# A change to a kernel

A Trainium2 kernel in raw Bass. Each change is traced through the code before it is run; then its result is given, and at the end why.

## The inputs

From the reference program:

~~~python
D_MODEL = 2048
BATCH = 1
SEQ = 256
DEPTH = 1
GLA_HEADS = 4
GLA_DK = D_MODEL // 16
GLA_DV = D_MODEL // 8
GLA_GATE_RANK = 16
GLA_GATE_TAU = 16.0
GLA_CHUNK = 64
CONV_WIDTH = 4
NSA_HEADS = 8
NSA_KV_HEADS = 2
NSA_GROUP = NSA_HEADS // NSA_KV_HEADS
NSA_HEAD_DIM = 128
CMP_BLOCK = 32
CMP_STRIDE = 16
CMP_HIDDEN = 128
SEL_BLOCK = 64
SEL_TOPK = 16
WINDOW = 512
Q_BLOCK = 128
D_FF = -(-8 * D_MODEL // (3 * 256)) * 256
EPS = 1e-6
NEG = -1e30
GLA_QK = GLA_HEADS * GLA_DK
GLA_VW = GLA_HEADS * GLA_DV
GLA_QKV = 2 * GLA_QK + GLA_VW
NSA_QW = NSA_HEADS * NSA_HEAD_DIM
NSA_KVW = NSA_KV_HEADS * NSA_HEAD_DIM
MIX_WIDTH = GLA_VW + NSA_QW
PROJ_SIZES = (GLA_QKV, GLA_GATE_RANK, GLA_VW, NSA_QW, NSA_KVW, NSA_KVW, NSA_KVW, NSA_KVW, NSA_KVW, NSA_KVW, 3 * NSA_HEADS)
PROJ_WIDTH = sum(PROJ_SIZES)
DEPTH_2 = 2
GRID_W = 64
CTX_LEN = 256
HEAD_DIM = 128
HALF_DIM = HEAD_DIM // 2
AXIS_FREQS = HEAD_DIM // 4
ROPE_THETA = 10000.0
N_HEADS_A = 8
N_KV_A = 2
N_HEADS_B = 8
N_KV_B = 2
def setup_inputs(seed=0):
    out = dict(first_inputs(seed))
    for name, value in second_inputs(seed + 1).items():
        if name != "x":
            out[name + "_2"] = value
    return out
def setup_inputs(seed=0):
    import zlib
    import numpy as np
    out = dict(_drawn_inputs(seed))
    spreads = {}
    factors = {'attn_norm_g': 4.352,
     'gla_gate_w2': 3.897,
     'gla_gate_b': 64.0,
     'gla_norm_g': 6.178,
     'nsa_q_norm_g': 8.0,
     'nsa_kc_norm_g': 46.251,
     'nsa_ks_norm_g': 8.0,
     'nsa_kw_norm_g': 8.0,
     'cmp_k_pos': 8.0,
     'ffn_norm_g': 10.877,
     'ev_pre_g_2': 3.793,
     'ev_post_g_2': 200.0,
     'ev_q_norm_2': 28.233,
     'ev_k_norm_2': 25.368,
     'ev_sink_2': 8.0,
     'od_mod_b_2': 9.674,
     'od_pre_g_2': 142.291,
     'od_post_g_2': 200.0,
     'cmp_v_pos': 8.0,
     'ev_mod_b_2': 4.012,
     'od_pool_scale_2': 22.47}
    for name, (base, spread) in spreads.items():
        noise = np.random.default_rng([zlib.crc32(name.encode()), seed]).standard_normal(out[name].shape)
        drawn = base * np.exp(spread * noise) if base else spread * noise
        out[name] = __import__('jax').numpy.asarray(drawn.astype(out[name].dtype))
    for name, factor in factors.items():
        out[name] = (out[name] * factor).astype(out[name].dtype)
    return out
~~~

## The kernel

This version passes the check below. Parts that the changes do not touch are left out, as marked.

~~~python
from contextlib import ExitStack
import numpy as np
import concourse.bass as bass
from concourse import mybir
F32 = mybir.dt.float32
F32R = mybir.dt.float32r
ACT = mybir.ActivationFunctionType
ALU = mybir.AluOpType
AX = mybir.AxisListType
P = 128
T = 256
TT = T // P
# ... lines 13 to 19 left out
CHUNK, TAU = 64, 16.0
NSA_H, CMP_W, CMP_STRIDE = 8, 32, 16
N_CMP = (T - CMP_W) // CMP_STRIDE + 1
FFN_TILES = 5632 // P
CHUNKS = (16, 16, 12)
assert sum(CHUNKS) == FFN_TILES
SCALE = DH ** -0.5
QT, KT, VT, GOUT = 0, 4, 8, 16
NQ, NKC, NVC, NKS, NKW, NVS, NVW, LAST = 24, 32, 34, 36, 38, 40, 42, 44
GATE_ROW = 32
STAGES = [("last", 1), ("conv", 16), ("gout", 8), ("nkv", 12), ("nq", 8), ("outg", 8), ("outn", 8),
          ("up0", 32), ("down0", 16), ("up1", 32), ("down1", 16), ("up2", 12), ("up2b", 12), ("down2", 16),
          ("ev_kv", 8), ("ev_q", 8), ("ev_q2", 8), ("ev_z", 16), ("ev_out", 16),
          ("od_u", 16), ("od_z", 16), ("pool", 4), ("od_out", 16)]
FIRST, COUNT = {}, {}
_s = 0
for _n, _c in STAGES:
    FIRST[_n], COUNT[_n] = _s, _c
    _s += _c
STEPS = _s
HALVES = 2 * STEPS
FIRST_LAYER = 61
L1_STORED = [44] + list(range(24)) + [36, 37, 38, 39, 32, 33, 34, 35, 40, 41, 42, 43] + list(range(24, 32))
def stored_half(s, c):
    if s < 45:
        return 2 * L1_STORED[s] + c
    part, k = divmod(s - 45, 8)
    return 90 + 2 * (2 * k + c) + part
STORED = {n: FIRST[n] for n in FIRST}
# ... lines 49 to 54 stand in the diff
MOD_GROUPS = {"up0": 0, "down0": 1, "up1": 2, "down1": 3, "up2": 4, "up2b": 5,
              "ev_kv": 6, "ev_q": 7, "ev_q2": 8, "ev_z": 9, "ev_out": 10, "od_z": 11}
SECOND = ("up0", "up1")
MOD_STAGES = list(MOD_GROUPS)
assert len(MOD_STAGES) == MOD_TILES // 8
def products(stage, k):
    if stage not in MOD_GROUPS:
        return ()
    n = COUNT[stage]
    if stage in SECOND:
        return (k // 2,) if k % 2 else ()
    return range(DT * k // n, DT * (k + 1) // n)
JOINT = ("gout", "nkv", "up0", "down0", "up1", "down1", "up2", "up2b", "ev_q", "ev_q2", "ev_z", "ev_out", "od_out")
LOW_ADDED = ("down0", "down1")
SUM_LAST = ("ev_out", "od_out")
def low_outs(stage, k):
    return sum(COUNT[n] for n in JOINT[:JOINT.index(stage)]) + k + 1
BOTH = (0, 1, 2, 3)
MOD_BANK = {"ev_kv": 4, "ev_q": 6, "ev_q2": 6, "ev_out": 7}
def mod_vecs(stage):
    return 2 if MOD_GROUPS[stage] in BOTH else 1
def mod_sums(stage, c):
    return sum(mod_vecs(n) for n in MOD_STAGES[:MOD_STAGES.index(stage)]) + c + 1
SUMS_OF = {"down0": "up0", "up1": "down0", "down1": "up1", "up2": "down1", "up2b": "up2", "down2": "up2b",
           "ev_q": "ev_kv", "ev_q2": "ev_q", "ev_z": "ev_q2", "ev_out": "ev_z"}
SUMS_STEP = {"ev_q2": 1, "ev_z": 1}
CMP_AT = 0
SIDE_HALVES = 2 * CMP_HALVES + 2 * MOD_TILES
def mod_half(stage, k):
    m = DT * MOD_STAGES.index(stage) + k
    return m + (2 * CMP_HALVES if m >= CMP_AT else 0), m
COLS = {}
_o = 0
for _n, _w in [("attn_g", 16), ("conv", 64), ("gate_b", 4), ("gla_g", 2), ("q_g", 1), ("kc_g", 1),
               ("ks_g", 1), ("kw_g", 1), ("k_pos", 32), ("v_pos", 32), ("ffn_g", 16), ("ev_pre", 16),
               ("ev_post", 16), ("od_pre", 16), ("od_post", 16), ("pool_s", 16), ("mod_b", 96),
               ("cvec", 32), ("ev_qn", 1), ("ev_kn", 1), ("sink", 8)]:
    COLS[_n] = (_o, _w)
    _o += _w
NCOLS = _o
CONS = {}
_o = 0
for _n, _w in [("ident", P), ("ones", P), ("above", P), ("below", P), ("rot", P), ("cos", T), ("sin", T),
               ("cmp_add", TT * N_CMP), ("cmp_ok", TT * N_CMP)]:
    CONS[_n] = (_o, _w)
    _o += _w
NCONS = _o
# ... lines 102 to 107 stand in the diff
HEAD_T = 40
def nsa_head(t, lag):
    h = t - lag - HEAD_T
    return h if 0 <= h < NSA_H else None
def nsa_pair(t, lag):
    j = t - lag - PAIR_T
    return j // 2 if 0 <= j < NSA_H and j % 2 == 0 else None
def steps(eng, stage, body, first=0, last=0, splits=(), between=None):
    n = COUNT[stage]
    for k in range(first):
        body(0, k)
    cuts = [first] + [k for k in splits if first < k < n - last] + [n - last]
    for k0, k1 in zip(cuts, cuts[1:]):
        if between is not None and k0 > first:
            between(k0)
        pairs = (k1 - k0) // 2
        if pairs:
            with eng.Fori(0, pairs) as i:
                body(i, k0)
                body(i, k0 + 1)
        for k in range(k0 + 2 * pairs, k1):
            body(0, k)
    for k in range(n - last, n):
        body(0, k)
def dve_reads(stage):
    n = 0
    for name, count in STAGES:
# ... lines 135 to 169 left out
def build(nc, x, ctx_in, w_main, w_side, cols_in, cons_in, gla_masks_in, counts_in, gate_w2_in, cmp_w2_in, out):
    stack = ExitStack()
    with stack:
        K = 1024
        sems = {}
        def S(name):
            if name not in sems:
                sems[name] = stack.enter_context(nc.semaphore(name))
            return sems[name]
        start = -(-nc.sbuf_base // 64) * 64
        def at(name, offset, shape, dtype=F32):
            return nc.alloc_sbuf_tensor_at(name, shape, dtype, offset=start + offset)
        RAW, HI, LO, SIDE, RES, B, A, PR, CO = (0, 16 * K, 32 * K, 48 * K, 64 * K, 80 * K, 112 * K, 144 * K, 189 * K)
# ... lines 183 to 193 left out
        pr = at("pr", PR, [P, 45, T])
# ... lines 195 to 203 left out
        table = small("table", [P, TABLE])
# ... lines 205 to 218 left out
        at_sink = small("at_sink", [P, 8])
        ctx_rs = small("ctx_rs", [P, TT])
        ctx_part = small("ctx_part", [P, TT, 2])
        x_part = small("x_part", [P, TT, 4])
        x_rs = small("x_rs", [P, TT])
        q_rs = small("q_rs", [P, TT, 8])
        q_nrs = small("q_nrs", [P, TT, 8])
        kq_g = small("kq_g", [P, 2])
        qn_neg = small("qn_neg", [P, 1])
        warm = small("warm", [P, 2])
        eps = small("eps", [P, 1])
        od_rs = small("od_rs", [P, T])
        od_shift = small("od_shift", [P, 32])
        o_rs = small("o_rs", [P, TT])
        x_tok = at("x_tok", B, [P, TT, D])
        x_sqr = at("x_sqr", B + 16 * K, [P, 2, 512])
        x_diag = at("x_diag", B + 20 * K, [P, TT, P])
        x_u = at("x_u", B + 24 * K, [P, 2, T])
        sq = at("sq", PR, [P, 16, T])
        sq2 = at("sq2", PR + 16 * K, [P, 16, T])
        ctx_sqr = at("ctx_sqr", PR, [P, TT, D])
        ctx_y = at("ctx_y", PR + 32 * K, [P, 2, 2, T])
        ctx_tok = at("ctx_tok", PR + 16 * K, [P, TT, D])
        g_sc = at("g_sc", B, [P, TT, 4, P])
        g_qe = at("g_qe", B + 4 * K, [P, 4, T])
        g_b = at("g_b", B + 8 * K, [P, 4, T])
        g_kd = at("g_kd", B + 12 * K, [P, 4, T])
# ... lines 246 to 252 stand in the diff
        g_keep = at("g_keep", PR + 40 * K, [P, 4, T])
        g_sq = at("g_sq", B + 8 * K, [P, 4, 2, T])
        g_y = at("g_y", B + 24 * K, [P, 2, 2, T])
        g_rs = at("g_rs", B + 28 * K, [P, 4, T])
        g_el = small("g_el", [P, 4, 4])
        gates = small("gates", [P, TT, 24])
        n_x = at("n_x", SIDE + 8 * K, [P, 2, CMP_W, CMP_COLS])
        n_sq = at("n_sq", PR + 8 * K, [P, 4, T])
        n_rs = at("n_rs", PR + 12 * K, [P, 4, T])
        n_qsq = at("n_qsq", PR + 16 * K, [P, 2, 2, T])
        prob0 = at("prob0", PR, [P, 2, 2, P])
        prob1 = at("prob1", PR + 2 * K, [P, 2, 2, T])
        pt_first = at("pt_first", PR + 6 * K, [P, 2, 2, T])
        pt_second = at("pt_second", PR + 10 * K, [P, 2, 2, P])
        pt_cmp = at("pt_cmp", PR + 12 * K, [N_CMP, 2, T])
        v_nsa = at("v_nsa", PR + 40 * K, [P, TT, 4, P])
        n_small = SIDE + 8 * K
        hid = at("hid", n_small, [P, 2 * 2 * N_CMP])
        hid_part = at("hid_part", n_small + 4 * K, [P, 2, P])
        c_sq = at("c_sq", n_small + 256, [P, 2 * N_CMP])
        c_rs = at("c_rs", n_small + 384, [P, 2 * N_CMP])
        k_cmp = at("k_cmp", n_small + 512, [P, 2 * N_CMP])
        v_cmp = at("v_cmp", n_small + 640, [N_CMP, 2, P])
        c_s = at("c_s", n_small + 1664, [P, 2, TT, 2, N_CMP])
        c_mx = at("c_mx", n_small + 2176, [P, TT, 2])
        c_den = at("c_den", n_small + 2208, [P, TT, 2])
        c_p = at("c_p", n_small + 2240, [P, 2, TT, 2, N_CMP])
# ... lines 280 to 303 left out
        ps = stack.enter_context(nc.psum_tensor("ps", [P, 8, 512], F32))
# ... lines 305 to 312 left out
        def cbc(ap, n):
            return ap.rearrange("p (a w) -> p a w", a=1).to_broadcast([ap.shape[0], n, ap.shape[1]])
# ... lines 315 to 336 left out
        def _(sp):
            sp.dma_start(cons[:, 0:2 * P], cons_in[:, 0:2 * P]).then_inc(S("ident_in"), 16)
            for q in range(4):
                part = slice(q * D // 4, (q + 1) * D // 4)
# ... lines 341 to 346 left out
            sp.dma_start(cons[:, 2 * P:NCONS], cons_in[:, 2 * P:NCONS]).then_inc(S("small_in"), 16)
            sp.dma_start(table[:, 0:7 * P], gla_masks_in).then_inc(S("small_in"), 16)
            sp.dma_start(gate_w2[0:16, :], gate_w2_in).then_inc(S("small_in"), 16)
            sp.dma_start(cmp_w2[:, :, :], cmp_w2_in).then_inc(S("small_in"), 16)
# ... lines 351 to 366 left out
            for stage, count in STAGES:
                if FIRST[stage] < FIRST_LAYER:
                    continue
                loads(stage)
                if stage == "down0":
                    sp.wait_ge(dve_read, dve_reads("down0"))
                    sp.dma_start(ctx_tok[:, :, :], ctx_in.rearrange("(a p) d -> p a d", p=P)).then_inc(S("ctx_in"), 16)
                    sp.dma_start(table[:, :], counts_in).then_inc(S("ctx_in"), 16)
            for n, (g0, g1) in enumerate(FINAL):
                for tt in range(TT):
                    sp.wait_ge(S("final"), TT * n + tt + 1)
                    sp.dma_start(out[tt * P:(tt + 1) * P, 256 * g0:256 * g1].rearrange("p (g j) -> p g j", j=256),
                                 res_tok[:, g0:g1, tt, :]).then_inc(S("stored"), 16)
            sp.wait_ge(S("stored"), 16 * len(FINAL) * TT)
        @block.gpsimd
        def _(pool):
            def side_load(i, n, free):
                if free is not None:
                    pool.wait_ge(*free)
                src = w_side[n] if isinstance(i, int) else w_side[bass.ds(i * 2 + n, 1)].rearrange("a p n -> (a p) n")
                pool.dma_start(side[:, n % 2, :], src).then_inc(side_full[n % 2], 16)
            def mod_loads(m0, m1):
                n0 = m0 + (2 * CMP_HALVES if m0 >= CMP_AT else 0)
                with pool.Fori(0, (m1 - m0) // 2) as i:
                    for e in range(2):
                        side_load(i, n0 + e, (mods_added, i * 2 + (m0 + e - 1)))
            pool.wait_ge(raw_full[3], 16)
            pool.memset(g_keep[:, :, :], 1.0).then_inc(S("g_set"), 1)
            pool.memset(g_q[:, :, :], 0.0).then_inc(S("g_set"), 1)
            pool.memset(g_k[:, :, :], 0.0).then_inc(S("g_set"), 1)
# ... lines 397 to 402 stand in the diff
                side_load(0, 2 * CMP_HALVES + j, (cmp_used, 2 * CMP_HALVES - 1 + j))
            def add_pair(k):
                pool.wait_ge(S("squared"), k + 1)
                if k == 0:
                    pool.tensor_copy(f_sum[:, :, :], f_sq[:, 0, :, :]).then_inc(S("squares_added"), 1)
                    return
                pool.wait_ge(S("squares_added"), k)
                pool.tensor_tensor(f_sum[:, :, :], f_sum[:, :, :], f_sq[:, k % 2, :, :], ALU.add)\
                    .then_inc(S("squares_added"), 1)
            def add_square(n, k):
                at0 = square_at(SUMMED[n])
                if k == 0:
                    pool.wait_ge(S("squared"), at0 + 1)
                    if n:
                        pool.wait_ge(S("sums_ready"), 1 + ROOTS.index(SUMMED[n - 1]))
                    pool.tensor_copy(sq_sum[:, :], sq_tile[:, 0, :]).then_inc(S("squares_added"), 1)
                    return
                pool.wait_ge(S("squared"), at0 + k + 1)
                pool.wait_ge(S("squares_added"), at0 + k)
                pool.tensor_tensor(sq_sum[:, :], sq_sum[:, :], sq_tile[:, k % 2, :], ALU.add)\
                    .then_inc(S("squares_added"), 1)
            def mods_and_squares(m0, n):
                for k in range(16):
                    if k < 15:
                        add_square(n, k)
                    else:
                        pool.wait_ge(S("sums_ready"), 1 + ROOTS.index(SUMMED[n]))
# ... lines 430 to 455 left out
        def _(pe):
# ... lines 457 to 477 left out
            def step(stage, i, k, act, kt=16, free=None, split=None):
# ... lines 479 to 483 left out
                for c in range(2):
                    if s == 1 and c == 1:
                        pe.wait_ge(S("x_diag"), 1)
                        pe.wait_ge(S("x_fd"), 3)
# ... lines 488 to 507 left out
            def context_first(chain):
                s, base = FIRST["ev_kv"], dve_reads("ev_kv")
                x_cols, ctx_cols = slice(0, T), slice(T, 2 * T)
# ... lines 511 to 585 left out
                        step(stage, i, k, act)
                    if chain is not None:
                        next(chain)
                    if stage in SUMS_OF and k == SUMS_STEP.get(stage, 0):
                        sum_mods(SUMS_OF[stage], 0)
                steps(pe, stage, body, first=COUNT[stage] if chain is not None else 2 if reads is not None else 0)
            def turn(src_ap, bank, at_col, rows=P, ncols=P, base=0):
                return pe.transpose(ps[0:ncols, bank, at_col:at_col + rows], src_ap, ident[base:base + rows, base:base + rows])
            def sum_mods(stage, c):
                g = MOD_STAGES.index(stage)
                pe.wait_ge(mods_added, DT * (g + 1))
                summed = mods_of(stage)[c]
                for t in range(8):
                    block = summed[:, t * P:(t + 1) * P]
                    if stage in MOD_BANK:
                        mm = pe.matmul(ps[:, MOD_BANK[stage], t:t + 1], block, ones[:, 0:1], start=True, stop=True)
                    else:
                        mm = turn(block, (6 if mod_vecs(stage) == 1 else 4 + 2 * c) + t // 4, (t % 4) * P)
                mm.then_inc(mods_summed, 1)
            def x_to_feature():
                for g in range(8):
                    if g % 2 == 0:
                        pe.wait_ge(S(f"x_in{g // 2}"), 16)
                    for f in range(2 * g, 2 * g + 2):
                        for tt in range(TT):
                            mm = turn(x_tok[:, tt, f * P:(f + 1) * P], g, (f % 2) * T + tt * P)
                    mm.then_inc(S("x_t"), 1)
# ... lines 613 to 623 stand in the diff
                    kv = c // CMP_HALVES
                    for b in range(8):
                        j = 8 * (c % CMP_HALVES) + b
                        rows = slice(CMP_COLS * (b % 4), CMP_COLS * (b % 4 + 1))
                        mm = pe.matmul(ps[rows, 7, kv * P:(kv + 1) * P], n_x[:, kv, j, :], side[:, c % 2, b * P:(b + 1) * P],
                                       start=j < 4, stop=j >= CMP_W - 4, skip_group_check=True,
                                       tile_position=(0, CMP_COLS * (b % 4)))
                    mm.then_inc(cmp_used, 1)
                def hidden():
                    pe.wait_ge(S("n_hid"), 1)
                    pe.wait_ge(S("n_kg"), 1)
                    for kv in range(2):
# ... lines 636 to 657 stand in the diff
                        pe.wait_ge(dve_read, 1)
                        for h in range(4):
                            mm = pe.matmul(ps[:, 2 + h // 2, (h % 2) * T:(h % 2 + 1) * T], gate_w2[0:16, h * P:(h + 1) * P],
                                           pr[0:16, LAST, :], start=True, stop=True)
                        mm.then_inc(S("g_z"), 1)
                        for tt in range(TT):
                            mm = turn(pr[GATE_ROW:GATE_ROW + 24, LAST, tt * P:(tt + 1) * P], 4, 32 * tt, rows=24,
                                      base=GATE_ROW)
                        mm.then_inc(S("n_gt"), 1)
# ... lines 667 to 678 stand in the diff
                            for h in range(4):
                                mm = turn(g_kd[:, h, tt * P:(tt + 1) * P], 2 + tt, h * P)
                        mm.then_inc(S("g_kt"), 1)
                    if t == 17:
                        pe.wait_ge(S("g_silu"), 2)
                        pe.wait_ge(S("g_ktok"), 1)
                        for tt in range(TT):
                            for f in range(8):
                                mm = turn(pr[:, VT + f, tt * P:(tt + 1) * P], (2, 6)[tt] + f // 4, (f % 4) * P)
                        mm.then_inc(S("g_vt"), 1)
                    if t in (19, 20, 21):
                        c = t - 19
                        if c == 0:
                            pe.wait_ge(S("g_vtok"), 2)
                        if c == 2:
                            pe.wait_ge(S("g_state"), 1)
                        tt, r0 = c // 2, (c % 2) * CHUNK
                        for h in range(4):
                            mm = pe.matmul(ps[:, STATE_BANKS[c] + h // 2, (h % 2) * 256:(h % 2 + 1) * 256],
                                           k_tok[r0:r0 + CHUNK, tt, h * P:(h + 1) * P],
                                           v_tok[r0:r0 + CHUNK, tt, h * 256:(h + 1) * 256], start=True, stop=True)
                        mm.then_inc(S("g_kv"), 1)
# ... lines 701 to 709 stand in the diff
                        if p2:
                            pe.wait_ge(S("g_rsr"), 1)
                        for e in range(2):
                            mm = pe.matmul(ps[:, 6, :], ones, g_sq[:, 2 * p2:2 * p2 + 2, e, :], start=e == 0, stop=e == 1)
                        mm.then_inc(S("g_ms"), 1)
                    for c in range(2 * CMP_HALVES):
                        if CMP_SLOT[c] == t:
                            if c % CMP_HALVES == 0:
                                pe.wait_ge(S("n_xr"), c // CMP_HALVES + 1)
                            compress(c)
                    if t == 35:
                        hidden()
                    if t == 34:
                        pe.wait_ge(S("n_sqr"), 1)
                        pe.wait_ge(S("g_yr"), 2)
                        for p2 in range(2):
                            mm = pe.matmul(ps[:, 2 + p2, :], ones, n_sq[:, 2 * p2:2 * p2 + 2, :], start=True, stop=True)
                        mm.then_inc(S("n_ms"), 1)
                    if t == 36:
                        pe.wait_ge(S("n_hid"), 3)
                        pe.wait_ge(S("g_yr"), 3)
                        pe.matmul(ps[:, 7, T:T + 2 * N_CMP], cmp_w2[:, 0, :], hid[:, 0:2 * N_CMP], start=True, stop=True)\
                          .then_inc(S("n_kc"), 1)
                        for kv in range(2):
                            mm = pe.matmul(ps[0:N_CMP, 4, kv * P:(kv + 1) * P],
                                           hid[:, (2 + kv) * N_CMP:(3 + kv) * N_CMP], cmp_w2[:, 1, :], start=True, stop=True)
                        mm.then_inc(S("n_vc"), 1)
# ... lines 737 to 773 left out
                    if h is not None:
# ... lines 775 to 779 left out
                        for part in range(2):
                            pe.matmul(out, v_nsa[:, 0, 2 * part + g, :], pt_first[:, b, part, :], start=part == 0, stop=False,
                                      skip_group_check=True)
                        pe.matmul(out, v_cmp[:, g, :], pt_cmp[:, b, :], start=False, stop=False, skip_group_check=True)
                        for part in range(2):
                            mm = pe.matmul(ps[:, 7, P:T], v_nsa[:, 1, 2 * part + g, :], pt_second[:, b, part, :],
                                           start=False, stop=part == 1, skip_group_check=True)
# ... lines 787 to 1008 left out
            for tt in range(TT):
                pe.matmul(ps[:, 2, tt:tt + 1], sq_sum[:, tt * P:(tt + 1) * P], ones[:, 0:1], start=tt == 0, stop=False,
                          skip_group_check=True)
            turn_y(15)
            pe.wait_ge(S("squared"), square_at("od_post") + 16)
            for tt in range(TT):
                mm = pe.matmul(ps[:, 2, tt:tt + 1], sq_tile[:, 1, tt * P:(tt + 1) * P], ones[:, 0:1], start=False, stop=True,
                               skip_group_check=True)
# ... lines 1017 to 1030 left out
        def _(act):
# ... lines 1032 to 1039 left out
            def low_half(stage, i, k, dst):
# ... lines 1041 to 1050 left out
                act.activation(dst(k), ps[:, s % 2, T:2 * T], ACT.Copy).then_inc(S("low_out"), 1)
# ... lines 1052 to 1091 left out
            def shift_hi(name, y, dst, shift):
                for f in range(16):
                    act.wait_ge(S("norm_y"), scaled(name, f))
                    if shift is None:
                        ins = act.activation(dst[:, f, :], y[:, f, :], ACT.Copy)
                    else:
                        ins = act.activation(dst[:, f, :], y[:, f, :], ACT.Identity, bias=shift(f))
                    ins.then_inc(S("norm_hi"), 1)
            def x_rounded(q):
                for f in range(4 * q, 4 * q + 4):
                    act.wait_ge(S("x_fd"), f // 2 + 1)
                    act.activation(a_hi[:, f, :], res[:, f, :], ACT.Copy, scale=col("attn_g", f)).then_inc(S("x_hi"), 1)
            def x_squares(q):
                act.wait_ge(S(f"x_in{q}"), 16)
                for tt in range(TT):
                    if q:
                        act.wait_ge(S("x_sums"), 2 * q - 1 + tt)
                    act.activation(x_sqr[:, tt, :], x_tok[:, tt, q * 512:(q + 1) * 512], ACT.Square,
                                   accum_out=x_part[:, tt, q:q + 1]).then_inc(S("x_sums"), 1)
# ... lines 1111 to 1119 left out
            def l1_chain():
                for t in range(FIRST_LAYER):
# ... lines 1122 to 1146 left out
                    if t == 8 or t - 1 in LV_T[:-1]:
                        lv = 0 if t == 8 else LV_T.index(t - 1) + 1
                        act.wait_ge(S("g_diff"), 2 * (lv + 1))
# ... lines 1150 to 1153 left out
                    if t == 10:
                        act.wait_ge(S("g_kdd"), 1)
                        act.activation(g_kd[:, :, :], g_kd[:, :, :], ACT.Exp, scale=1.0 / TAU).then_inc(S("g_exp"), 1)
                        act.activation(g_qe[:, :, :], g_b[:, :, :], ACT.Exp, scale=1.0 / TAU).then_inc(S("g_exp"), 1)
                        act.activation(g_el[:, :, :], g_b[:, :, CHUNK - 1:T:CHUNK], ACT.Exp, scale=1.0 / TAU)\
# ... lines 1159 to 1165 left out
                    if t == 18:
                        act.wait_ge(S("g_vt"), 1)
                        for tt in range(TT):
                            bank = (2, 6)[tt]
                            act.activation(v_tok[:, tt, :], ps[:, bank:bank + 2, :].rearrange("p a n -> p (a n)"), ACT.Copy)\
                               .then_inc(S("g_vtok"), 1)
                    if t in (25, 26):
                        for h in (2 * (t - 25), 2 * (t - 25) + 1):
                            act.wait_ge(S("g_o"), h + 1)
                            act.activation(g_sq[:, h, :, :], ps[:, O_BANKS[h], :].rearrange("p (e t) -> p e t", e=2),
# ... lines 1176 to 1268 left out
            def ctx_chain():
                for t in range(16):
                    if t < 2 * TT:
                        act.wait_ge(S("ctx_in"), 32)
                        tt, part = t // 2, slice((t % 2) * D // 2, (t % 2 + 1) * D // 2)
# ... lines 1274 to 1440 left out
        def _(dve):
# ... lines 1442 to 1464 left out
            def read_mods(stage, c=0):
                t0, vecs = 8 * MOD_GROUPS[stage], mod_vecs(stage)
                dst = mods[:, t0:t0 + 8, c]
# ... lines 1468 to 1470 left out
                else:
                    bank = 6 if vecs == 1 else 4 + 2 * c
                    turned = ps[:, bank:bank + 2, :].rearrange("p a (m n) -> p (a m) n", n=P)
                    then(dve.tensor_reduce(dst, turned, AX.X, ALU.add))
                    summed = dst
                ins = dve.tensor_tensor(dst, summed, col("mod_b", t0, 8), ALU.add)
# ... lines 1477 to 1509 left out
            def mean_to_rstd(name, src, dst, width):
                dve.wait_ge(S("sums_ready"), ROOTS.index(name) + 1)
                dve.tensor_scalar(dst, src, 1.0 / width, EPS, ALU.mult, ALU.add).then_inc(S("root_ready"), 1)
                dve.wait_ge(S("root_ready"), rooted(name, 2))
                dve.reciprocal(dst, dst).then_inc(S("root_ready"), 1)
                dve.wait_ge(S("root_ready"), rooted(name, 3))
            def norm(name, src, y, gain, shift, hi_t, lo_t):
                mean_to_rstd(name, ps[:, 4 if name == "ev" else 2, 0:T], rstd[:, :], D)
                for n in range(18):
# ... lines 1519 to 1522 left out
                    if f < 0:
                        continue
# ... lines 1525 to 1549 left out
            for g in range(8):
                dve.wait_ge(S("x_t"), g + 1)
                dve.tensor_copy(res[:, 2 * g:2 * g + 2, :], ps[:, g, :].rearrange("p (a t) -> p a t", a=2))\
                   .then_inc(S("x_fd"), 1)
                dve.wait_ge(S("x_fd"), g + 1)
# ... lines 1555 to 1561 left out
            def x_root():
                dve.wait_ge(S("x_sums"), 8)
# ... lines 1564 to 1568 left out
                dve.tensor_tensor(x_diag[:, :, :], cbc(ident, TT), vbc(x_rs[:, :], P), ALU.mult).then_inc(S("x_diag"), 1)
# ... lines 1570 to 1612 left out
            def od_read(dst, at, done):
                def read(i, k, bank):
                    b = 5 + k if dst is u_t and k < 2 else bank
                    dve.tensor_tensor(dst[:, k, :], ps[:, b, 2:T + 2], od_rs[:, :], ALU.mult)
# ... lines 1617 to 1627 left out
                    dve.tensor_tensor(tile(pr, i, k + t0), psum_tile(bank), rstd_row, ALU.mult).then_inc(dve_read, 1)
                return read
            flat = "p a t -> p (a t)"
            def l1_chain():
                def level_views(t, half):
                    v = t.rearrange("p a t -> p (a t)").rearrange("p (n w) -> p n w", w=2 * half)
                    return v[:, :, 0:half], v[:, :, half:2 * half]
                def level_diff(lv):
                    half = 1 << lv
                    b_first, b_second = level_views(g_b[:, :, :], half)
                    d_first, d_second = level_views(g_d[:, :, :], half)
                    mid = b_first[:, :, half - 1:half].to_broadcast([P, 4 * T // (2 * half), half])
                    dve.tensor_tensor(d_first, mid, b_first, ALU.subtract).then_inc(S("g_diff"), 1)
                    dve.tensor_tensor(d_second, b_second, mid, ALU.subtract).then_inc(S("g_diff"), 1)
                def level_mul(lv):
                    half = 1 << lv
                    dve.wait_ge(S("g_dec"), lv + 1)
                    if lv:
                        dve.wait_ge(S("g_s"), lv + 1)
                    else:
                        dve.wait_ge(S("g_silu"), 1)
                        dve.wait_ge(S("g_set"), 5)
                    k1, _ = level_views(pr[:, KT:KT + 4, :], half)
                    _, q2 = level_views(pr[:, QT:QT + 4, :], half)
                    d1, d2 = level_views(g_d[:, :, :], half)
                    dve.tensor_tensor(level_views(g_k[:, :, :], half)[0], k1, d1, ALU.mult).then_inc(S("g_mul"), 1)
                    dve.tensor_tensor(level_views(g_q[:, :, :], half)[1], q2, d2, ALU.mult).then_inc(S("g_mul"), 1)
# ... lines 1655 to 1671 stand in the diff
                    for g in range(2):
                        for part in range(2):
                            v = pr[:, src_t + g, 16 * part:16 * part + 16 * N_CMP].rearrange("p (n j) -> p j n", j=16)
                            dst = n_x[:, kv, 16 * part:16 * part + 16, g * N_CMP:(g + 1) * N_CMP]
                            ins = dve.tensor_tensor(dst, v, vbc(col(pos, 16 * part, 16), N_CMP), ALU.add)
                    ins.then_inc(S("n_xr"), 1)
                for t in range(FIRST_LAYER):
                    if t == 0:
                        x_root()
                    if t == 4:
                        dve.wait_ge(S("g_soft"), 1)
                        for h in range(4):
                            ins = dve.tensor_scalar(g_kd[:, h, :], ps[:, 2 + h // 2, (h % 2) * T:(h % 2 + 1) * T],
                                                    col("gate_b", h), 0.0, ALU.add, ALU.min)
                        ins.then_inc(S("g_v"), 1)
                    if t == 5:
                        dve.wait_ge(S("g_v"), 1)
                        dve.wait_ge(S("g_soft"), 3)
                        dve.tensor_tensor(g_kd[:, :, :], g_kd[:, :, :], g_d[:, :, :], ALU.subtract).then_inc(S("g_v"), 1)
                    if t == 6:
                        dve.wait_ge(S("g_v"), 2)
                        dve.wait_ge(S("g_set"), 5)
                        dve.tensor_tensor_scan(g_b[:, :, :].rearrange(flat), g_keep[:, :, :].rearrange(flat),
                                               g_kd[:, :, :].rearrange(flat), 0.0, ALU.mult, ALU.add).then_inc(S("g_v"), 1)
                    if t == 7:
                        dve.wait_ge(S("g_v"), 3)
                        level_diff(0)
                        last = g_b[:, :, :].rearrange(flat).rearrange("p (n w) -> p n w", w=CHUNK)
                        dve.tensor_tensor(g_kd[:, :, :].rearrange(flat).rearrange("p (n w) -> p n w", w=CHUNK),
                                          last[:, :, CHUNK - 1:CHUNK].to_broadcast([P, 16, CHUNK]), last, ALU.subtract)\
                           .then_inc(S("g_kdd"), 1)
                    if t == 10:
                        level_mask(1, LEVELS)
                    if t - 1 in LV_T:
                        lv = LV_T.index(t - 1)
                        level_mask(lv + 2, lv)
                    if t in LV_T:
                        lv = LV_T.index(t)
                        level_mul(lv)
                        if lv + 1 < LEVELS:
                            level_diff(lv + 1)
                    if t == 11:
                        dve.wait_ge(S("g_exp"), 1)
                        dve.tensor_tensor(g_kd[:, :, :], pr[:, KT:KT + 4, :], g_kd[:, :, :], ALU.mult).then_inc(S("g_kdr"), 1)
                    if t == 12:
                        dve.wait_ge(S("g_exp"), 2)
                        dve.tensor_tensor(g_qe[:, :, :], pr[:, QT:QT + 4, :], g_qe[:, :, :], ALU.mult)
                    if t in (20, 21, 22):
# ... lines 1720 to 1723 left out
                        if c == 0:
                            ins = dve.tensor_copy(state[:, 0, :], src)
                        else:
                            dve.wait_ge(S("g_state"), c)
                            for h in range(4):
                                part = slice(h * 256, (h + 1) * 256)
                                ins = dve.scalar_tensor_tensor(out=state[:, c, part], in0=state[:, c - 1, part],
# ... lines 1731 to 1747 left out
                    if 32 <= t < 36:
# ... lines 1749 to 1754 left out
                        for e in range(2):
                            ins = dve.scalar_tensor_tensor(out=y[:, e, :], in0=ps[:, O_BANKS[h], e * T:(e + 1) * T],
# ... lines 1757 to 1762 left out
                    if t == 30:
                        dve.wait_ge(S("small_in"), 64)
# ... lines 1765 to 1803 left out
                    if h is not None:
                        dve.wait_ge(S("at_sc"), h + 1)
                        n = 4 * (h % 2)
                        for tt in range(TT):
                            src = ps[:, 2 + tt, 0:2 * P * (tt + 1)].rearrange("p (a n) -> p a n", a=2)
                            blk = src[:, :, tt * P:(tt + 1) * P]
                            then(dve.tensor_tensor(blk, blk, cbc(con("above"), 2), ALU.add))
# ... lines 1811 to 1815 left out
                    if j is not None:
# ... lines 1817 to 1824 left out
                        for tt in range(TT):
                            add_a = CONS["cmp_add"][0] + tt * N_CMP
                            cs = c_s[:, j % 2, tt, :, :]
                            ins = dve.tensor_tensor(cs, cs, cbc(cons[:, add_a:add_a + N_CMP], 2), ALU.add)
# ... lines 1829 to 1834 left out
                    if j is not None:
# ... lines 1836 to 1841 left out
                        for tt in range(TT):
                            ok_a = CONS["cmp_ok"][0] + tt * N_CMP
                            cs = c_s[:, j % 2, tt, :, :]
                            ins = dve.tensor_tensor(cs, cs, cbc(cons[:, ok_a:ok_a + N_CMP], 2), ALU.mult)
# ... lines 1846 to 1909 left out
            def split_out(i, per, n, other, dst_k, dst=(b_hi, b_lo)):
# ... lines 1911 to 1914 left out
                bh, bl = [t[:, dst_k:dst_k + 1, :] if isinstance(i, int) else t[:, bass.ds(i * per + dst_k, 1), :]
                          for t in dst]
# ... lines 1917 to 1958 left out
            for c, n in enumerate(CHUNKS):
                done = sum(CHUNKS[:c])
                for name, tile0 in ((f"up{c}", 0), ("up2b", 6)):
                    if name == "up2b" and c < len(CHUNKS) - 1:
                        continue
# ... lines 1964 to 1981 left out
            def ev_chain():
                def rope(n, t0, read, tmp, gain):
                    pair, low, high = pr[:, t0:t0 + 2, :], slice(0, P // 2), slice(P // 2, P)
                    dve.wait_ge(dve_read, read)
                    for dst, src in ((low, high), (high, low)):
# ... lines 1987 to 1990 left out
                        ins = dve.scalar_tensor_tensor(out=tmp[dst, :, :], in0=pr[src, t0:t0 + 2, :], scalar=by,
                                                       in1=cbc(cons[src, CONS["sin"][0]:CONS["sin"][0] + T], 2),
                                                       op0=ALU.mult, op1=ALU.mult)
                    then(ins)
                    if gain:
                        then(dve.scalar_tensor_tensor(out=pair, in0=pair, scalar=col("ev_qn"), in1=cbc(con("cos"), 2),
                                                      op0=ALU.mult, op1=ALU.mult))
                    else:
                        then(dve.tensor_tensor(pair, pair, cbc(con("cos"), 2), ALU.mult))
                    dve.tensor_tensor(pair, pair, tmp, ALU.add).then_inc(S("e_rope"), 1)
                    dve.wait_ge(S("e_rope"), n + 1)
                for t in range(SLOTS):
# ... lines 2003 to 2051 left out
                    if j is not None and j < 4:
                        q = slice(2 * j, 2 * j + 2)
# ... lines 2054 to 2073 left out
            def z_read(done, k0, dst):
                def read(i, k, bank):
                    other = tile(pr, i, k + k0)
                    dve.wait_ge(S("ea_out"), k + 1)
                    split_out(i, 2, FFN_TILES + done + k, other, k, dst)
# ... lines 2079 to 2097 left out
            def scale_post(q):
                part = slice(4 * q, 4 * q + 4)
                dve.tensor_tensor(sq2[:, part, :], pr[:, part, :], cbc(rstd[:, :], 4), ALU.mult).then_inc(S("ev_post_y"), 1)
            def add_post(q):
                part = slice(4 * q, 4 * q + 4)
# ... lines 2103 to 2125 left out
            def pool_op(g, n):
# ... lines 2127 to 2136 left out
                elif n == g + 2:
                    lag = (1 << g) - 1
                    then(dve.tensor_tensor(y, a_buf[:, :, lag:lag + T], cbc(table[:, g * T:(g + 1) * T], 4), ALU.mult))
# ... lines 2140 to 2156 left out
            def od_rest(g):
                for n in range(0, 4, 2):
                    f = slice(4 * g + n, 4 * g + n + 2)
# ... lines 2160 to 2201 left out
def _shape_constants():
# ... lines 2203 to 2219 left out
    masks = []
    for lv in range(LEVELS):
        h = 1 << lv
        masks.append((i // (2 * h) == j // (2 * h)) & (i % (2 * h) < h) & (j % (2 * h) >= h))
    masks.append(i == j)
    masks = np.concatenate(masks, axis=1).astype(np.float32)
# ... lines 2226 to 2229 left out
    return cons, masks, np.concatenate(counts, axis=1)
def _pack(a):
# ... lines 2232 to 2243 left out
    at = 0
    for n in CHUNKS:
        f = slice(at * P, (at + n) * P)
# ... lines 2247 to 2277 left out
    cons, masks, counts = _shape_constants()
    cmp_w2 = np.stack([np.asarray(a["cmp_k_w2"])[0], np.asarray(a["cmp_v_w2"])[0]], axis=1)
    return {
        "x_in": np.asarray(a["x"])[0], "ctx_tok": np.asarray(a["ctx_2"])[0], "w_main": w_main, "w_side": w_side,
        "cols_in": cols, "cons_in": cons, "masks_in": masks, "counts_tab": counts,
# ... lines 2283 to 2295 left out
~~~

## The check

Each version is built for the chip and then run in the instruction-level simulator with its race detector on. The run must end, and the outputs must be finite and agree with the reference within bounds. A version can fail by a data race, a semaphore race, a deadlock, NaN or inf, wrong values, a read of memory that it has not written, or a refusal by the build. The simulator fills memory that was never written with NaN and refuses most reads of bytes that still belong to an earlier tile. The race detector takes semaphore waits and drains, with what follows from them, as order. Queue order serves between TensorE's matmuls and transposes, except in the row-tile case below; on another engine it does not order a compute instruction's write after an earlier compute instruction's read, whatever the distance. It also counts as data races, when nothing orders them, two engines on one PSUM bank and 32-partition quadrant, reads included; two matmuls from different row tiles of one tiling mode into one bank and quadrant; and two Pool instructions in which different Q7 cores both read or both write the same 16 partitions, the cores being counted from each operand's start partition. A wait on an engine's compute instruction covers its earlier compute instructions. Most reads of SBUF or PSUM bytes last written under another tensor's name are refused, padding included.

## Change 1, to the kernel above

~~~diff
--- before.py
+++ after.py
@@ -49,6 +49,7 @@
 STORED["pool"], STORED["od_z"] = FIRST["od_z"], FIRST["od_z"] + COUNT["pool"]
 CMP_HALVES = 4
 CMP_COLS = 32
+COL_TILE = 32
 CMP_SLOT = (28, 28, 29, 30, 31, 32, 33, 34)
 HID_AT = 320
 MOD_TILES = 96
@@ -102,6 +103,7 @@
 O_BANKS = (2, 3, 4, 5)
 STATE_BANKS = (2, 6, 2)
 LEVELS = 6
+MASKS_SET, SCORES_SET = 6, 7
 TABLE = 4 * T
 LV_T = (10, 13, 16, 18, 20, 22)
 PAIR_T = 39
@@ -246,7 +248,8 @@
         state = at("state", B + 16 * K, [P, 3, 1024])
         k_tok = at("k_tok", B + 28 * K, [P, TT, 512])
         v_tok = at("v_tok", PR + 8 * K, [P, TT, 1024])
-        g_tmp = at("g_tmp", PR + 24 * K, [P, TT, 4, P])
+        g_acc = at("g_acc", PR + 24 * K, [P, TT * 4, CHUNK])
+        g_tmp = at("g_tmp", PR + 26 * K, [P, TT * 4, CHUNK])
         g_q = at("g_q", PR + 28 * K, [P, 4, T])
         g_d = at("g_d", PR + 32 * K, [P, 4, T])
         g_k = at("g_k", PR + 36 * K, [P, 4, T])
@@ -397,6 +400,14 @@
             pool.memset(n_x[:, :, :, 2 * N_CMP:CMP_COLS], 0.0).then_inc(S("g_set"), 1)
             pool.wait_ge(S("g_set"), 1)
             pool.memset(g_keep[:, :, 0:T:CHUNK], 0.0).then_inc(S("g_set"), 1)
+            pool.wait_ge(S("small_in"), 64)
+            pool.wait_ge(S("g_set"), MASKS_SET - 1)
+            masks = table[CHUNK:P, 0:(LEVELS + 1) * P].rearrange("p (m t) -> p m t", t=P)
+            pool.tensor_copy(masks[:, :, 0:CHUNK], masks[:, :, CHUNK:P]).then_inc(S("g_set"), 1)
+            pool.wait_ge(S("x_sums"), 8)
+            pool.wait_ge(S("x_fd"), 8)
+            pool.wait_ge(S("g_set"), MASKS_SET)
+            pool.memset(g_sc[:, :, :, :], 0.0).then_inc(S("g_set"), 1)
             for j in range(2 * CMP_HALVES):
                 side_load(0, j, (cmp_used, j - 1) if j >= 2 else None)
             for j in range(2):
@@ -613,11 +624,15 @@
             pe.wait_ge(S("ident_in"), 16)
             x_to_feature()
             def l1_chain():
-                def gla_scores(q, k):
+                def gla_scores(n, q, k):
                     for tt in range(TT):
                         for h in range(4):
-                            mm = pe.matmul(ps[:, 4 + tt, h * P:(h + 1) * P], k(h)[:, tt * P:(tt + 1) * P],
-                                           q(h)[:, tt * P:(tt + 1) * P], start=True, stop=True)
+                            at_col = (4 * tt + h) * CHUNK
+                            for o in range(0, P, COL_TILE):
+                                q0 = tt * P + o // CHUNK * CHUNK
+                                mm = pe.matmul(ps[o:o + COL_TILE, 4 + n % 2, at_col:at_col + CHUNK],
+                                               k(h)[:, tt * P + o:tt * P + o + COL_TILE], q(h)[:, q0:q0 + CHUNK],
+                                               start=True, stop=True, tile_position=(0, o))
                     mm.then_inc(S("g_s"), 1)
                 def compress(c):
                     pe.wait_ge(side_full[c % 2], 16 * (c // 2 + 1))
@@ -636,22 +651,24 @@
                         mm = pe.matmul(ps[:, 7, HID_AT + 32 * kv:HID_AT + 32 * (kv + 1)], hid_part[:, kv, :], fold,
                                        start=True, stop=True)
                     mm.then_inc(S("n_hid"), 1)
-                def outputs(h):
-                    bank, started = O_BANKS[h], False
-                    for e in range(2):
-                        rows = slice(h * 256 + e * P, h * 256 + (e + 1) * P)
-                        for tt in range(TT):
-                            o_ap = ps[:, bank, e * T + tt * P:e * T + (tt + 1) * P]
-                            pe.matmul(o_ap, v_tok[:, tt, rows], g_sc[:, tt, h, :], start=not started, stop=False,
-                                      skip_group_check=True)
-                            started = True
-                            for c in (2 * tt, 2 * tt + 1):
-                                if c == 0:
-                                    continue
-                                mm = pe.matmul(ps[:, bank, e * T + c * CHUNK:e * T + (c + 1) * CHUNK],
-                                               state[:, c - 1, rows], g_qe[:, h, c * CHUNK:(c + 1) * CHUNK],
-                                               start=False, stop=e == 1 and c == 3, skip_group_check=True)
-                    mm.then_inc(S("g_o"), 1)
+                def outputs(heads):
+                    for h in heads:
+                        for e in range(2):
+                            rows = slice(h * 256 + e * P, h * 256 + (e + 1) * P)
+                            for tt in range(TT):
+                                o_ap = ps[:, O_BANKS[h], e * T + tt * P:e * T + (tt + 1) * P]
+                                pe.matmul(o_ap, v_tok[:, tt, rows], g_sc[:, tt, h, :], start=(e, tt) == (0, 0), stop=False,
+                                          skip_group_check=True)
+                    for h in heads:
+                        for e in range(2):
+                            for c in range(1, T // CHUNK):
+                                for o in range(0, P, COL_TILE):
+                                    r0 = h * 256 + e * P + o
+                                    mm = pe.matmul(ps[o:o + COL_TILE, O_BANKS[h], e * T + c * CHUNK:e * T + (c + 1) * CHUNK],
+                                                   state[:, c - 1, r0:r0 + COL_TILE], g_qe[:, h, c * CHUNK:(c + 1) * CHUNK],
+                                                   start=False, stop=(e, c) == (1, 3), skip_group_check=True,
+                                                   tile_position=(0, o))
+                        mm.then_inc(S("g_o"), 1)
                 for t in range(FIRST_LAYER):
                     if t == 2:
                         pe.wait_ge(S("small_in"), 64)
@@ -667,12 +684,13 @@
                     if t == 9:
                         pe.wait_ge(S("g_silu"), 1)
                         pe.wait_ge(S("n_gs"), 1)
-                        gla_scores(lambda h: pr[:, QT + h, :], lambda h: pr[:, KT + h, :])
+                        gla_scores(1, lambda h: pr[:, QT + h, :], lambda h: pr[:, KT + h, :])
                     if t in LV_T:
                         lv = LV_T.index(t)
                         pe.wait_ge(S("g_mul"), 2 * (lv + 1))
-                        pe.wait_ge(S("g_msk"), 2 * (lv + 1))
-                        gla_scores(lambda h: g_q[:, h, :], lambda h: g_k[:, h, :])
+                        if lv:
+                            pe.wait_ge(S("g_msk"), lv)
+                        gla_scores(lv + 2, lambda h: g_q[:, h, :], lambda h: g_k[:, h, :])
                     if t == 12:
                         pe.wait_ge(S("g_kdr"), 1)
                         for tt in range(TT):
@@ -701,9 +719,8 @@
                     if t in (24, 25):
                         if t == 24:
                             pe.wait_ge(S("g_state"), 3)
-                            pe.wait_ge(S("g_add"), 2 * LEVELS)
-                        for h in (2 * (t - 24), 2 * (t - 24) + 1):
-                            outputs(h)
+                            pe.wait_ge(S("g_add"), LEVELS + 1)
+                        outputs((2 * (t - 24), 2 * (t - 24) + 1))
                     if t in (26, 27):
                         p2 = t - 26
                         pe.wait_ge(S("g_sqr"), 2 * p2 + 2)
@@ -1655,17 +1672,24 @@
                     dve.wait_ge(S("g_mul"), 2 * (lv + 1))
                 def level_mask(n, m):
                     dve.wait_ge(S("g_s"), n)
-                    dst = g_sc if n == 1 else g_tmp
-                    for tt in range(TT):
-                        if n > 2:
-                            dve.wait_ge(S("g_add"), 2 * (n - 2) - 1 + tt)
-                        dve.tensor_tensor(dst[:, tt, :, :], ps[:, 4 + tt, :].rearrange("p (h t) -> p h t", h=4),
-                                          cbc(table[:, m * P:(m + 1) * P], 4), ALU.mult).then_inc(S("g_msk"), 1)
-                    if n > 1:
-                        for tt in range(TT):
-                            dve.wait_ge(S("g_msk"), 2 * (n - 1) + tt + 1)
-                            dve.tensor_tensor(g_sc[:, tt, :, :], g_sc[:, tt, :, :], g_tmp[:, tt, :, :], ALU.add)\
-                               .then_inc(S("g_add"), 1)
+                    if n == 1:
+                        dve.wait_ge(S("g_set"), MASKS_SET)
+                    if n > 2:
+                        dve.wait_ge(S("g_add"), n - 2)
+                    dst = g_acc if n == 1 else g_tmp
+                    dve.tensor_tensor(dst[:, :, :], ps[:, 4 + n % 2, :].rearrange("p (a t) -> p a t", t=CHUNK),
+                                      cbc(table[:, m * P:m * P + CHUNK], TT * 4), ALU.mult).then_inc(S("g_msk"), 1)
+                    if n == 1:
+                        return
+                    dve.wait_ge(S("g_msk"), n)
+                    if n <= LEVELS:
+                        dve.tensor_tensor(g_acc[:, :, :], g_acc[:, :, :], g_tmp[:, :, :], ALU.add).then_inc(S("g_add"), 1)
+                        return
+                    dve.wait_ge(S("g_set"), SCORES_SET)
+                    for r in (0, CHUNK):
+                        rows = slice(r, r + CHUNK)
+                        dve.tensor_tensor(g_sc[rows, :, :, rows].rearrange("p a h t -> p (a h) t"), g_acc[rows, :, :],
+                                          g_tmp[rows, :, :], ALU.add).then_inc(S("g_add"), 1)
                 def pooled_inputs(kv):
                     src_t, pos = ((NKC, "k_pos"), (NVC, "v_pos"))[kv]
                     dve.wait_ge(dve_read, (27, 29)[kv])
~~~

### Trace

1. Hunks.
- Constants: `COL_TILE = 32`, `MASKS_SET, SCORES_SET = 6, 7`.
- SBUF: `g_acc` at PR+24K and `g_tmp` at PR+26K, each [P, 8, 64] fp32, 2048 bytes. Together they fill the old 4 KiB `g_tmp` range, up to `g_q` at PR+28K.
- Pool: a copy inside `table` on partitions 64..127, a memset of `g_sc`, two new `g_set` increments, new waits on `small_in`, `x_sums`, `x_fd`.
- PE `gla_scores(n, ...)`: column-tiled matmuls into one bank, `4 + n % 2`.
- PE `outputs(heads)`: score matmuls first, then column-tiled state matmuls; `g_o` once per head.
- PE waits: `g_msk >= lv`, `g_add >= 7`.
- DVE `level_mask`: one multiply per call, `g_acc` accumulation, final write into diagonal blocks of `g_sc`.

2. `g_set` count. Three printed memsets, the `n_x` memset and the strided `g_keep` memset give 5, which agrees with `dve.wait_ge(S("g_set"), 5)`. The copy makes 6 and the `g_sc` memset 7. Can different increments meet the wait for 5? The copy waits `g_set >= MASKS_SET - 1 = 5` and the memset waits 6, so values 5, 6 and 7 each have one fixed set of producers.

3. The Pool mask copy. Source `masks[:, :, 64:128]` and destination `masks[:, :, 0:64]` both start at partition 64, in SBUF, with disjoint columns; 7*128 = 896 columns fit `TABLE` = 1024. The writer is the `table[:, 0:7 * P]` DMA, one of four `small_in` increments, covered by the wait for 64. Does the copy conflict over Q7 cores with a neighbour? Counted from start partition 64, its cores differ from those of a start-0 access to the same partitions, but it is ordered behind the five memsets (wait 5) and ahead of the `g_sc` memset (wait 6). The overwritten block is rows 64..127, columns 0..63 of each mask. DVE reads it after `g_set >= 6` at n = 1, and later calls follow that wait on the same queue. The mask condition `i // (2*h) == j // (2*h)` with 2h ≤ 64 never crosses a 64-chunk, so the off-diagonal blocks were zero and dropping them is exact.

4. The `g_sc` memset, B..B+4K, aliases `x_tok`. Readers of `x_tok`: the ACT squares (8 `x_sums` increments) and the PE transposes (`x_t` g+1, waited on before each `x_fd` increment). `x_sums >= 8` and `x_fd >= 8` cover both. Neither producer depends on Pool work placed after this point, since `x_to_feature` and the squares wait on input DMAs and on no Pool work, so no cycle forms. `side_load` is delayed but first consumed at t = 28.

5. Names. `g_acc` is first written in full at n = 1 (DVE t = 10), `g_tmp` in full at n = 2, each before its read. `g_sc` off-diagonal blocks come from the memset under the name `g_sc`; PE reads them after `g_add >= 7`, which follows `g_set >= 7` on DVE.

6. Score matmuls. tt = 0, h = 0: `at_col` = 0; o = 0, 32 give q0 = 0; o = 64, 96 give q0 = 64. tt = 1, h = 3: `at_col` = 448..512, inside the bank; q0 = 128 or 192. Keys on partitions o..o+32 meet the queries of their own chunk. Each matmul is start and stop, so cleared bits lose no data. All 128 partitions by 512 columns are written. The output's start partition o equals the column position in `tile_position=(0, o)`, as the Trainium skill page "TensorE: Matmul & The Clock Gate" requires; row tile is 0 throughout.

7. Bank alternation and `g_msk`. Call n writes bank 4 + n%2: n = 1 bank 5 (t = 9), n = 2 bank 4 (t = 10), n = 3 bank 5 (t = 13), n = 7 bank 5 (t = 22). `g_msk` reaches n after mask n. For lv ≥ 1, call n = lv+2 needs mask n-2 = lv done: `g_msk >= lv` matches. For lv = 0, bank 4's last printed reader is the gate reader behind `n_gs`, waited on at t = 9. DVE reads the other bank meanwhile. `level_mul(lv)` waits `g_s >= lv+1`, which is the call that read `g_q`, `g_k`, unchanged.

8. `g_add`. n = 2..6 give 1..5; n = 7 gives 6 and 7, matching `LEVELS + 1`. The `g_tmp` rewrite at n = 3 waits `g_add >= 1` (the add of n = 2); at n = 7 it waits 5. The add at n = 2 waits `g_msk >= 2`, covering both operands. The two final adds write disjoint partitions, and both inputs start on the same partition r. The view `(a h)` merges strides 512 and 128×4 cleanly, shape [64, 8, 64]. Could the wait for 7 be met early? It needs all seven DVE increments.

9. `outputs`, PSUM bits. For head h the first matmul (e, tt) = (0, 0) has start and covers 128 partitions, clearing the bank's bits. The other three 128-column blocks overwrite where bits are clear, as the Trainium skill page "PSUM — Partial Sum Buffer" states. The state matmuls then add on columns e*256+64..e*256+256 in each quadrant, where bits are set. Heads use separate banks, so the second head's start leaves the first intact. c = 1..3 uses `state[:, c-1]`, the same set as before. The second `for h` loop ends in `mm.then_inc`; matmuls complete in program order per the TensorE page, so `g_o` = h+1 covers head h.

10. Bank ownership at t = 24. Heads 0, 1 write banks 2, 3, after `g_state >= 3` and `g_add >= 7`. At t = 25 banks 4, 5 are written; mask 6 (bank 4) and mask 7 (bank 5) precede `g_add` 7. ACT reads bank 2 after `g_o >= 1` while PE writes head 1's state terms in bank 3: different banks. Does PE touch bank h after `g_o` = h+1? Not within `outputs`, where the state loop of head h is its last writer; the later writes of banks 2 and 3 at t = 34 and bank 4 at t = 36 wait on `g_yr`. Banks 4 and 5 may also serve the projection steps' split outputs; those lines are left out.

11. Removed waits. The old `g_msk >= 2(lv+1)` gave PE order after mask lv+1; the new one gives mask lv only. What else rested on it? DVE order at t = 10 is mask 1, then `level_mul(0)`, and PE waits `g_mul >= 2`, so mask 1 is covered. At t = 11 mask 2 runs, `level_mul(1)` at t = 13 follows; in general mask lv+1 precedes `level_mul(lv)` on DVE, so `g_mul >= 2(lv+1)` supplies the old order. The DVE read of `g_qe` ordering is unchanged: the t = 12 write precedes later `g_add` increments.

12. Weighing. Counts, banks, names and values close on printed lines. The riskiest new access is the Pool memset of `g_sc` over `x_tok`, closed by `x_sums >= 8` and `x_fd >= 8`; next is the in-place `table` copy, closed by `g_set` 5 and 6. Residual risk lies in the builder's handling of full-width and column-tiled matmuls in one accumulation, and in omitted lines. The version is expected to pass.

Verdict before the run: it passes the check (chance of passing: 80 in 100).

### Result

The version passed the check. It also gave the right result on a Trainium2 chip.

## Why change 1 passed

A near version failed with a data race:

~~~text
RaceCondition: Serialization hazard (Pool instruction with Q7 core 4 writing SBUF partitions 64-79 then Pool instruction with Q7 core 0 writing SBUF partitions 64-79): the earlier instruction is Pool instruction #9 and engine Pool is only synchronized with Pool instructions through #5 when the current instruction issues; two Q7 cores both reading, or both writing, the same 16 SBUF partitions at the same time can corrupt data and hang the Pool engine (seen on trn2 hardware). Make the Pool engine wait for the earlier instruction's completion before it issues the current one.
Earlier instruction:
[cut]
~~~

From that version to this one:

~~~diff
--- before.py
+++ after.py
@@ -402,8 +402,10 @@
             pool.memset(g_keep[:, :, 0:T:CHUNK], 0.0).then_inc(S("g_set"), 1)
             pool.wait_ge(S("small_in"), 64)
+            pool.wait_ge(S("g_set"), MASKS_SET - 1)
             masks = table[CHUNK:P, 0:(LEVELS + 1) * P].rearrange("p (m t) -> p m t", t=P)
             pool.tensor_copy(masks[:, :, 0:CHUNK], masks[:, :, CHUNK:P]).then_inc(S("g_set"), 1)
             pool.wait_ge(S("x_sums"), 8)
             pool.wait_ge(S("x_fd"), 8)
+            pool.wait_ge(S("g_set"), MASKS_SET)
             pool.memset(g_sc[:, :, :, :], 0.0).then_inc(S("g_set"), 1)
             for j in range(2 * CMP_HALVES):
~~~

The weakest place was the new Pool `tensor_copy` inside `table`. Its operands, `table[CHUNK:P, ...]`, start at partition 64, while the memsets around it start at partition 0.

The deciding rule comes from the check and the message. Q7 cores are counted from the operand's start partition, and two different cores must not both write the same 16 partitions unordered, whatever the tensor. A start-0 memset gives partitions 64-79 to core 4; the copy gives them to core 0. That is the pair in the message.

The near version lacked `pool.wait_ge(S("g_set"), MASKS_SET - 1)`. Before the copy, the only wait on Pool's own work was `g_set >= 1`, the `g_keep` fill; `small_in` is incremented by DMAs. The message names instruction #9 with order only through #5. The names are cut, but the numbers fit: with the `g_keep` fill as #5, the five memsets are #5 to #9, so #9 is the strided `g_keep` memset, and the copy is the only printed Pool instruction that gives partitions 64-79 to core 0. The wait for 5 covers all five memsets.

The second wait, `g_set >= MASKS_SET` (6), orders the `g_sc` memset (core 4) behind the copy (core 0). The message shows only the other direction; removing that wait alone was not run.

The Trainium skill page "GPSIMD Engine Reference" states that consecutive Pool instructions are no barrier between cores. The message adds that this overlap can corrupt data and hang Pool on trn2.

The trace in hindsight. Step 3 decided it, with step 2's `g_set` count: the waits for 5 and 6 fence the start-64 copy on both sides. Step 12 ranked this second, behind the `g_sc` memset over `x_tok`.

Step 11's main claim holds: masks 1 to 6 run at t = 10, 11, 14, 17, 19 and 21, each ahead of `level_mul(0)` to `level_mul(5)` at t = 10, 13, 16, 18, 20 and 22. Two sentences of the trace are wrong without changing the verdict. Step 7 says that DVE reads the other bank meanwhile, but PE's wait on `g_mul >= 2(lv+1)` already follows mask lv+1, so that read is over before call lv+2 starts. Step 11 speaks of a DVE read of `g_qe`, but the access that the `g_add` wait orders behind the DVE write at t = 12 is PE's read in `outputs`.

Steps 4, 7 and 10 rested partly on left-out lines. The passes settle the doubt over mixing full-width and column-tiled matmuls in one accumulation.

To carry over. When a change adds a Pool compute instruction whose operand starts at a partition other than 0, count the Q7 cores from that start. Check that a wait or an explicit drain separates it from the Pool instructions before and after it in which other cores read the partitions that it reads, or write those that it writes, even in other tensors.
